# A change to a kernel

A Trainium2 kernel in Tile. Each change is traced through the code before it is run; then its result is given, and at the end why.

## The inputs

From the reference program:

~~~python
D_MODEL = 1024
BATCH = 1
SEQ = 512
DEPTH = 2
MLA_HEADS = 8
MLA_NOPE = 64
MLA_ROPE = 32
MLA_V = 64
MLA_Q_RANK = 256
MLA_KV_RANK = 128
ROPE_BASE = 10000.0
Q_BLOCK = 128
POS_MAX_OFFSET = 4096
MLSTM_HEADS = 4
MLSTM_DH = 64
MLSTM_CHUNK = 64
M_INIT = -1e30
SSD_HEADS = 4
SSD_HEADDIM = 64
SSD_GROUPS = 2
SSD_HPG = SSD_HEADS // SSD_GROUPS
SSD_STATE = 128
SSD_CONV = 5
SSD_CHUNK = 128
MLA_OUT = MLA_HEADS * MLA_V
MLSTM_W = MLSTM_HEADS * MLSTM_DH
SSD_INNER = SSD_HEADS * SSD_HEADDIM
MIX_WIDTH = MLA_OUT + MLSTM_W + SSD_INNER
SSD_CONV_DIM = SSD_INNER + 2 * SSD_GROUPS * SSD_STATE
IN_SIZES = (MLA_Q_RANK, MLA_KV_RANK, MLA_ROPE,
            MLSTM_W, MLSTM_W, MLSTM_W, MLSTM_W, 4 * MLSTM_HEADS,
            SSD_INNER, SSD_CONV_DIM, 2 * SSD_HEADS)
IN_WIDTH = sum(IN_SIZES)
N_GROUPS = 4
EXPERTS_PER_GROUP = 4
N_EXPERTS = N_GROUPS * EXPERTS_PER_GROUP
TOP_K = 2
D_EXPERT = 256
DEEPNORM_ALPHA = (2 * DEPTH) ** 0.25
DEEPNORM_BETA = (8 * DEPTH) ** -0.25
def setup_inputs(seed=0):
    out = dict(first_inputs(seed))
    for name, value in second_inputs(seed + 1).items():
        if name != "x":
            out[name + "_2"] = value
    return out
def setup_inputs(seed=0):
    import zlib
    import numpy as np
    out = dict(_drawn_inputs(seed))
    spreads = {}
    factors = {'mla_q_norm': 8.0,
     'mla_kv_norm': 8.0,
     'mlstm_norm': 6.533,
     'ssd_conv_b': 3.964,
     'ssd_d': 8.0,
     'ssd_norm': 4.462,
     'router_group_b': 5.733,
     'router_expert_b': 7.81}
    for name, (base, spread) in spreads.items():
        noise = np.random.default_rng([zlib.crc32(name.encode()), seed]).standard_normal(out[name].shape)
        drawn = base * np.exp(spread * noise) if base else spread * noise
        out[name] = __import__('jax').numpy.asarray(drawn.astype(out[name].dtype))
    for name, factor in factors.items():
        out[name] = (out[name] * factor).astype(out[name].dtype)
    return out
~~~

## The kernel

This version passes the check below. Parts that the changes do not touch are left out, as marked.

~~~python
import math
from contextlib import ExitStack, nullcontext
import numpy as np
import concourse.bass as bass
import concourse.tile as tile
from concourse import mybir
from concourse._compat import with_exitstack
from concourse.masks import make_identity
F32 = mybir.dt.float32
F16 = mybir.dt.float16
BF16 = mybir.dt.bfloat16
I32 = mybir.dt.int32
AF = mybir.ActivationFunctionType
ALU = mybir.AluOpType
AX = mybir.AxisListType
PSUM = bass.MemoryType.PSUM
DRAM = bass.MemoryType.DRAM
P = 128
T = 512
NT = 4
D = 1024
KD = 8
DEPTH = 2
AS = 16.0
NEG = -1.0e30
ALPHA = (2 * DEPTH) ** 0.25
NEXP = 16
CAP = 104
def pow2(fan_in):
    return float(2 ** round(math.log2(8.0 * math.sqrt(fan_in))))
WS_IN = pow2(1024)
WS_UQ = pow2(256)
WS_UKV = pow2(128)
WS_DN = pow2(256)
WS_FD = pow2(2816)
class Kern:
    YT = 4
    NL = 2
    EW = 3
    def __init__(self, ctx, tc, ap, out, tap=None):
        self.ctx, self.tc, self.nc, self.ap, self.out = ctx, tc, tc.nc, ap, out
        self.tap = tap or (lambda *a: None)
        p = lambda name, bufs, **k: ctx.enter_context(self.pool(name, bufs, **k))
        self.cst = p("cst", 1)
        self.wst = p("wst", 2)
        self.wsp = p("wsp", 4)
        self.xtp = p("xtp", 1)
        self.sm = p("sm", 2)
        self.ps = p("ps", 1, space=PSUM)
        self.drg = p("drg", 1, space=DRAM)
        self.xT = self.xT_tiles(self.xtp, "xT")
        self.xn = "xn"
        self.consts()
    def pool(self, name, bufs=1, **k):
        return self.tc.tile_pool(name=name, bufs=bufs, reuse_waits="tile", **k)
    def acc(self, name="acc", tag=None):
        self.turn = not getattr(self, "turn", False)
        return self.ps.tile([P, 512], F32, tag=tag or ("acc" if self.turn else "acm"), name=name, bufs=2)
    def pss(self, name="pss"):
        return self.ps.tile([P, 512], F32, tag="s", name=name, bufs=2)
    def psx(self, name="psx"):
        return self.ps.tile([P, 512], F32, tag="acm", name=name, bufs=2)
    def pso(self, name="pso", dt=F32, n=512):
        return self.ps.tile([P, n], dt, tag="o", name=name, bufs=2)
    def consts(self):
        nc, c = self.nc, self.cst
        self.idf = c.tile([P, P], F32, name="idf")
        make_identity(nc, self.idf)
        self.idh = c.tile([P, P], F16, name="idh")
        nc.vector.tensor_copy(self.idh, self.idf)
        self.idb = c.tile([P, P], BF16, name="idb")
        nc.vector.tensor_copy(self.idb, self.idf)
        with self.pool("ct", 1) as ct:
            self.masks(ct.tile([P, P], F32, name="rel"))
    def masks(self, rel):
        nc, c = self.nc, self.cst
        nc.gpsimd.iota(rel, pattern=[[1, P]], base=0, channel_multiplier=-1,
                       allow_small_or_imprecise_dtypes=True)
        self.m_lt = c.tile([P, P], F32, name="m_lt")
        nc.vector.tensor_scalar(self.m_lt, rel, 0.0, NEG, op0=ALU.is_lt, op1=ALU.mult)
        self.m_gt = c.tile([P, P], F32, name="m_gt")
        nc.vector.tensor_scalar(self.m_gt, rel, 0.0, NEG, op0=ALU.is_gt, op1=ALU.mult)
        self.m_ltb = c.tile([P, P], BF16, name="m_ltb")
        nc.vector.tensor_copy(self.m_ltb, self.m_lt)
        self.m_gtb = c.tile([P, P], BF16, name="m_gtb")
        nc.vector.tensor_copy(self.m_gtb, self.m_gt)
        sel = c.tile([8, 8], F16, name="sel0")
        nc.vector.tensor_scalar(sel, rel[:8, :8], 0.0, 256.0, op0=ALU.is_equal, op1=ALU.mult)
        self.sel = c.tile([8, 8, P], F16, name="sel")
        nc.vector.tensor_copy(self.sel, sel.unsqueeze(2).to_broadcast([8, 8, P]))
    def wstage(self, src, n, pool, bufs=2):
        st = pool.tile([P, 2048], F32, tag="wst", name="wst", bufs=bufs)
        self.nc.sync.dma_start(st[:, :n], src)
        return st
    def wpair(self, pool):
        return [pool.tile([P, 2048], F16, tag=i, name=i) for i in ("wh", "wl")]
    def wsplit(self, st, n, scale, pair, eng=None):
        nc = self.nc
        wh, wl = pair
        for a in range(0, n, 1024):
            b = min(n, a + 1024)
            nc.scalar.activation(wh[:, a:b], st[:, a:b], AF.Copy, scale=scale)
            (eng or nc.vector).scalar_tensor_tensor(wl[:, a:b], st[:, a:b], scale, wh[:, a:b],
                                                    op0=ALU.mult, op1=ALU.subtract)
        return wh, wl
    def wload(self, src, n, scale):
        return self.wsplit(self.wstage(src, n, self.wst), n, scale, self.wpair(self.wsp))
    def split(self, hi, lo, src, scale=1.0):
        nc = self.nc
        self.last_act = nc.scalar.activation(hi, src, AF.Copy, scale=scale)
        self.last_dve = nc.vector.scalar_tensor_tensor(lo, src, scale, hi, op0=ALU.mult, op1=ALU.subtract)
        return self.last_act.ins, self.last_dve.ins
    def mm3(self, out, ah, al, bh, bl, start, stop):
        mm = self.nc.tensor.matmul
        mm(out, ah, bh, start=start, stop=False)
        mm(out, ah, bl, start=False, stop=False)
        mm(out, al, bh, start=False, stop=stop)
    def rsqrt(self, name, a, n):
        nc = self.nc
        y = self.sm.tile([P, 32], F32, tag="rs_y", name=name)[:, :n]
# ... lines 121 to 134 left out
    def xT_tiles(self, pool, tag):
        return [pool.tile([P, KD, T], F16, tag=tag + i, name=tag + i) for i in "hl"]
# ... lines 137 to 164 left out
    def router(self, pool, l):
# ... lines 166 to 168 left out
        w = [pool.tile([P, KD, 20], F16, name="wr" + i) for i in "hl"]
# ... lines 170 to 182 left out
    def rms_x(self, pool, x, g):
        nc = self.nc
        xn = pool.tile([P, D], F32, tag=self.xn, name="xn", bufs=self.YT if self.xn == "yt" else 2)
# ... lines 186 to 237 left out
        ps = self.pso("mixT")
# ... lines 239 to 306 left out
    def params1(self, l):
        nc, c = self.nc, self.p1
        pr = {}
        for name, n in (("gq", 2), ("gkv", 1), ("cw", 6 * 6)):
# ... lines 311 to 317 left out
        ps = self.acc(name, tag)
# ... lines 319 to 452 left out
        L, I = rows
# ... lines 454 to 463 left out
        nc.vector.tensor_tensor(ub, I, cs_, op=ALU.subtract)
# ... lines 465 to 515 left out
        ps = self.pso("decb")
# ... lines 517 to 627 left out
        ps = self.pso("mxT")
# ... lines 629 to 635 left out
    def softmax_T(self, scores, scale, starts, halves):
        nc, out = self.nc, []
        for s in range(NT):
# ... lines 639 to 643 left out
            if halves:
                hl = self.ptile().bitcast(F16).rearrange("p (a t) -> p a t", a=2)
                nc.scalar.activation(hl[:, 0, c:], e[:, c:], AF.Copy)
                nc.vector.tensor_tensor(hl[:, 1, c:], e[:, c:], hl[:, 0, c:], op=ALU.subtract)
                e = hl
            out.append(e)
        return out
    def values(self, pool, tag, nh, d, h0, h1):
# ... lines 652 to 691 left out
    def ssd_conv(self, b, pr, xh, xl, cC, cD, sd, u):
        nc, p1, p2 = self.nc, self.q1, self.p2
        cw = pr["cw"].rearrange("p (b k) -> p b k", b=6)
# ... lines 695 to 703 left out
        nc.scalar.activation(y, xp[:, 0:T], AF.Identity, scale=cw[:, b, 0:1], bias=cw[:, b, 5:6])
        for k in range(1, 5):
            nc.vector.scalar_tensor_tensor(y, xp[:, k:k + T], cw[:, b, k:k + 1], y,
                                           op0=ALU.mult, op1=ALU.add)
        th = p2.tile([P, T], F32, tag="tmp", name="cvt", bufs=2)
        nc.scalar.activation(th, y, AF.Tanh, scale=0.5)
        dst = y if b < 2 else sd["bc"][:, b - 2]
        nc.vector.scalar_tensor_tensor(dst, th, 1.0, y, op0=ALU.add, op1=ALU.mult)
# ... lines 712 to 720 left out
    def ssd_gate(self, xh, xl, cC, sd, u):
        nc, p2, sz = self.nc, self.p2, sd["sz"]
        for t in range(NT):
# ... lines 724 to 729 left out
            th = p2.tile([P, 256], F32, tag="zth", name="zth")
            nc.scalar.activation(th, ps[:, :256], AF.Tanh, scale=0.5 * u)
            nc.vector.scalar_tensor_tensor(sz[:, t, :], th, 1.0, ps[:, :256], op0=ALU.add, op1=ALU.mult)
# ... lines 733 to 744 left out
        ps = self.pss("diag")
# ... lines 746 to 789 left out
        ps = self.blocks(B, C)
# ... lines 791 to 882 left out
        ps, c, U = self.psx("mlU"), 0, {}
# ... lines 884 to 900 left out
        ps = self.blocks(k[i][r], q[i][r])
# ... lines 902 to 971 left out
    def moe(self, l, cur):
        nc, tc = self.nc, self.tc
        with ExitStack() as es:
            mp = es.enter_context(self.pool("mp", 1))
            m2 = es.enter_context(self.pool("m2", 2))
# ... lines 977 to 996 left out
            msk = mp.tile([P, NT, NEXP], F32, name="msk")
            cmb = mp.tile([P, NT, NEXP], F32, name="cmb")
            mskh = mp.tile([P, NT, NEXP], F16, name="mskh")
# ... lines 1000 to 1023 left out
            for t in range(NT):
                for t2 in range(t + 1):
                    nc.tensor.matmul(ps[:, NEXP * t:NEXP * (t + 1)], self.tri if t2 == t else self.ones_h,
                                     mskh[:, t2], start=t2 == 0, stop=t2 == t)
            pos = mp.tile([P, NT, NEXP], F32, name="pos")
            nc.vector.tensor_copy(pos, ps[:, :NT * NEXP].rearrange("p (t e) -> p t e", t=NT))
            inb = mp.tile([P, NT, NEXP], F32, name="inb")
            nc.vector.scalar_tensor_tensor(inb, pos, float(CAP), msk, op0=ALU.is_lt, op1=ALU.mult)
            ovf = mp.tile([P, NT, NEXP], F32, name="ovf")
# ... lines 1033 to 1041 left out
            posm = mp.tile([P, NT, NEXP], F32, name="posm")
            nc.vector.scalar_tensor_tensor(posm, pos, 1.0, inb, op0=ALU.add, op1=ALU.mult)
            nc.vector.tensor_scalar(posm, posm, -1.0, None, op0=ALU.add)
            def onehots(e0):
                ohs = m2.tile([P, 2 * T], F16, tag="ohs", name="ohs")[:, :NT * 2 * CAP]
                ohs = ohs.rearrange("p (t e c) -> p t e c", t=NT, e=2)
                for e in range(2):
                    for t in range(NT):
                        nc.vector.tensor_scalar(ohs[:, t, e], self.iota_h[:, :CAP], posm[:, t, e0 + e:e0 + e + 1], None,
                                                op0=ALU.is_equal)
                return ohs
            def select(ohs, e):
                xt = [m2.tile([P, KD, P], F16, tag="xgt%d" % i, name="xgt%d" % i)[:, :, :CAP] for i in range(2)]
                for h in range(2):
                    for i in range(2):
                        ps = (self.pso, self.psx)[i]("sel")
                        for k in range(4):
                            c = (4 * h + k) * P
                            for t in range(NT):
                                nc.tensor.matmul(ps[:, k * CAP:(k + 1) * CAP], cur["xrow"][t][:, i, c:c + P], ohs[:, t, e],
                                                 start=t == 0, stop=t == NT - 1)
                        (nc.scalar.copy, nc.vector.tensor_copy)[i](xt[i][:, 4 * h:4 * h + 4],
                                                                   ps[:, :4 * CAP].rearrange("p (k t) -> p k t", k=4))
# ... lines 1065 to 1067 left out
            V = mp.tile([P, NT, NEXP, 5], F16, name="V")
            nc.gpsimd.memset(V[:, :, :, 4], 1.0)
            nc.vector.tensor_copy(V[:, :, :, 0], self.tok.unsqueeze(2).to_broadcast([P, NT, NEXP]))
            cr = mp.tile([P, NT, NEXP], F32, name="cr")
# ... lines 1072 to 1077 left out
            cov = mp.tile([P, NEXP, NT], F32, name="cov")
# ... lines 1079 to 1088 left out
            def stage(n):
                while len(st) < min(n, 3 * NEXP):
# ... lines 1091 to 1095 left out
            def fetch(n, eng=None):
                while len(ws) < min(n, 3 * NEXP):
                    c = len(ws)
                    stage(c + 1)
                    ws.append(self.wsplit(st[c], 2048, WS_IN if c % 3 < 2 else WS_DN, keep(c), eng))
            def front(e, xt):
                return self.expert_in(lambda i: ws[3 * e + i], lambda k: (xt[0][:, k], xt[1][:, k]))
            fetch(2 * self.EW)
            stage(11)
            fetch(8)
            stage(13)
            sidx = mp.tile([P, 2, NEXP], I32, name="sidx")
            cw = mp.tile([P, NEXP], F32, name="cwt")
            row = mp.tile([P, NEXP], F32, name="row")
            def slots(e0, ohs):
                eg = slice(e0, e0 + 2)
                ps = self.pss("slots")
                for e in range(2):
                    for t in range(NT):
                        nc.tensor.matmul(ps[:CAP, 5 * e:5 * e + 5], ohs[:, t, e], V[:, t, e0 + e],
                                         start=t == 0, stop=t == 3)
                sl = m2.tile([P, 2, 5], F32, tag="sl", name="sl")[:CAP]
                nc.vector.tensor_copy(sl, ps[:CAP, :10].rearrange("p (e c) -> p e c", e=2))
                nc.vector.tensor_copy(sidx[:CAP, 0, eg], sl[:, :, 0])
                nc.vector.tensor_scalar(sl[:, :, 4], sl[:, :, 4], -1024.0, 1024.0, op0=ALU.mult, op1=ALU.add)
                nc.vector.tensor_tensor(row[:CAP, eg], sl[:, :, 4], sl[:, :, 0], op=ALU.add)
                nc.vector.tensor_copy(sidx[:CAP, 1, eg], row[:CAP, eg])
                nc.vector.tensor_tensor(cw[:CAP, eg], sl[:, :, 3], sl[:, :, 2], op=ALU.add)
                nc.vector.tensor_tensor(cw[:CAP, eg], cw[:CAP, eg], sl[:, :, 1], op=ALU.add)
                return nc.vector.tensor_scalar(cw[:CAP, eg], cw[:CAP, eg], 0.5 * us * us / 4096.0, None, op0=ALU.mult)
            def feats(xg):
                xt, n = [], xg.shape[0]
                for i in range(2):
                    pt = self.pso("xgT", F16, 1024)
                    for k in range(KD):
                        nc.tensor.transpose(pt[:, k * n:(k + 1) * n], xg[:, i * D + k * P:i * D + (k + 1) * P],
                                            self.idh[:n, :n])
                    s = m2.tile([P, KD, P], F16, tag="xgt%d" % i, name="xgt%d" % i)[:, :, :n]
                    nc.scalar.copy(s, pt[:, :KD * n].rearrange("p (k t) -> p k t", k=KD))
                    xt.append(s)
                return xt
            def gather(e):
                xg = self.xg.tile([P, 2 * D], F16, tag="xg", name="xg")[:CAP]
                nc.gpsimd.indirect_dma_start(out=xg, out_offset=None, in_=xr_d,
                                             in_offset=bass.IndirectOffsetOnAxis(ap=sidx[:CAP, 0, e:e + 1], axis=0))
                xgs[e] = xg
            def back(e, h):
                dn = ws[3 * e + 2]
                if e < NEXP - self.NL:
                    yt = m2.tile([P, D], F32, tag="yt", name="yt", bufs=self.YT)[:CAP]
                    def put(n, py):
                        nc.scalar.activation(yt[:, n * 512:(n + 1) * 512], py, AF.Copy, scale=1.0 / (AS * WS_DN))
                    self.expert_out(h, dn, put)
                    nc.gpsimd.indirect_dma_start(out=cur["res"], in_=yt, in_offset=None,
                                                 out_offset=bass.IndirectOffsetOnAxis(ap=sidx[:CAP, 1, e:e + 1], axis=0),
                                                 bounds_check=T - 1, oob_is_err=False, compute_op=ALU.add)
                    return
                y = self.ew[0].tile([P, 2, D], F16, tag="wst", name="y", bufs=3)[:CAP]
                oht = m2.tile([P, 2 * T], F16, tag="ohs", name="oht")[:CAP, :T]
                nc.vector.tensor_scalar(oht, self.iota_h[:CAP], row[:CAP, e:e + 1], None, op0=ALU.is_equal)
                def put(n, py):
                    s = slice(n * 512, (n + 1) * 512)
                    self.split(y[:, 0, s], y[:, 1, s], py, 1.0 / WS_DN)
                self.expert_out(h, dn, put)
                ys.append((oht, y))
            last = slots(0, ohs)
            xgs = {}
            gather(1)
            slots(2, onehots(2))
            ps = [p for p in front(0, xt[0])][0]
            with tc.issue_after(last.ins):
                fetch(9)
            gather(2)
            gather(3)
            xt.append(feats(xgs[1]))
            slots(4, onehots(4))
            ys, mx = [], []
            fetch(9)
            for e in range(NEXP):
                if e + 4 < NEXP:
                    gather(e + 4)
                if e + 2 < NEXP:
# ... lines 1178 to 1185 stand in the diff
                if e == NEXP - 2:
                    self.overflow(l, m2, oi, cov, xr_d, feats, mx)
                ps = nps
                if e % 2 == 0 and e + 6 < NEXP:
                    slots(e + 6, onehots(e + 6))
                if e == NEXP - self.NL - 1:
                    for t in range(NT):
                        x = self.xg.tile([P, D], F32, tag="xg", name="mx")
                        nc.gpsimd.dma_start(x, cur["res"][t * P:(t + 1) * P])
                        mx.append(x)
            self.xT = self.xT_tiles(self.xtp, "xT")
            nx = self.begin("mix1", l + 1) if l + 1 < DEPTH else self.begin("mix2", 0)
            gain = self.norm_gain(nx, self.ew[1], "wl")
            self.xn = "yt"
            g, b = self.ln_rows(self.ew[1], "ln2", l, nx["kind"], 1.0 / AS, "wh")
            for t, x in enumerate(mx):
                ps2 = []
                for h in range(2):
                    hs = slice(h * 512, (h + 1) * 512)
                    ps = (self.psx, self.pss)[h]("ysum")
                    ps2.append(ps)
                    for i, (oht, y) in enumerate(ys):
                        for j in range(2):
                            nc.tensor.matmul(ps, oht[:, t * P:(t + 1) * P], y[:, j, hs],
                                             start=i + j == 0, stop=False)
                    nc.tensor.matmul(ps, self.ida, x[:, hs], start=False, stop=True)
                with tc.issue_after(done[t == 1]) if t else nullcontext():
                    done = self.layernorm(x, ps2, 1.0 / AS, g, b)
                self.finish(nx, m2, t, x, gain)
                if t == 0:
                    first = self.last_dve.ins
            nx["after"] = (done[1], self.last_act.ins)
            nx["first"] = first
            self.xn = "xn"
            return nx
    def expert_in(self, gu, xk, tag="acc"):
        ps = self.acc("gu", tag)
        for k in range(KD):
            hi, lo = xk(k)
            if k == 0:
                ps = ps[:hi.shape[1]]
            if k % 4 == 0:
                wh, wl = gu(k // 4)
            s = slice((k % 4) * 512, (k % 4 + 1) * 512)
            self.mm3(ps, hi, lo, wh[:, s], wl[:, s], k == 0, k == KD - 1)
            if k == 3:
                yield ps
    def expert_mid(self, m2, ps, c):
        nc = self.nc
        us = 1.0 / (AS * WS_IN)
        n = ps.shape[0]
        th = m2.tile([P, 256], F32, tag="eth", name="eth")[:n]
        nc.scalar.activation(th, ps[:, :256], AF.Tanh, scale=0.5 * us)
        nc.vector.scalar_tensor_tensor(th, th, 1.0, ps[:, :256], op0=ALU.add, op1=ALU.mult)
        nc.vector.scalar_tensor_tensor(th, th, c, ps[:, 256:], op0=ALU.mult, op1=ALU.mult)
        pt = self.pss("hT")
        for k in range(2):
            nc.tensor.transpose(pt[:, k * n:(k + 1) * n], th[:, k * P:(k + 1) * P], self.idf[:n, :n])
        hh = m2.tile([P, 2, P], F16, tag="ehh", name="ehh")[:, :, :n]
        hl = m2.tile([P, 2, P], F16, tag="ehl", name="ehl")[:, :, :n]
        return hh, hl, self.split(hh, hl, pt[:, :2 * n].rearrange("p (k t) -> p k t", k=2), AS)
    def expert_out(self, h, dn, put):
        for n in range(2):
            py = self.acc("ey", "acm")[:h[0].shape[2]]
            for k in range(2):
                s = slice(k * 1024 + n * 512, k * 1024 + (n + 1) * 512)
                self.mm3(py, h[0][:, k], h[1][:, k], dn[0][:, s], dn[1][:, s], k == 0, k == 1)
            put(n, py)
    def overflow(self, l, m2, oi, cov, rows, feats, sums):
        nc, tc = self.nc, self.tc
        n = nc.values_load(oi[:1, :1], min_val=0, max_val=2 * T)
        with tc.If(n > 0):
            with tc.For_i(0, NEXP, 1) as e:
                def load(src, scale):
                    w = [self.wsp.tile([P, 2048], F16, tag="w" + i, name="wo") for i in "hl"]
                    for h in (slice(0, D), slice(D, 2 * D)):
                        st = m2.tile([P, D], F32, tag="yt", name="wos", bufs=self.YT)
                        nc.sync.dma_start(st, src[:, h])
                        self.split(w[0][:, h], w[1][:, h], st, scale)
                    return w
                for t, x in enumerate(sums):
                    c = m2.tile([P, 1], F32, tag="ovc", name="ovc")
                    nc.vector.tensor_copy(c, cov[:, bass.ds(e, 1), t])
                    r = m2.tile([P, 2 * D], F16, tag="yt", name="ro", bufs=self.YT)
                    nc.sync.dma_start(r, rows[t * P:(t + 1) * P])
                    xt = feats(r)
                    def put(h, ps):
                        xs = x[:, h * 512:(h + 1) * 512]
                        nc.vector.scalar_tensor_tensor(xs, ps, 1.0 / (AS * WS_DN), xs, op0=ALU.mult, op1=ALU.add)
                    for ps in self.expert_in(lambda i: load(self.ap["w_gu"][l, e, i], WS_IN),
                                             lambda k: (xt[0][:, k], xt[1][:, k]), "acm"):
                        pass
                    h = self.expert_mid(m2, ps, c)
                    self.expert_out(h, load(self.ap["w_dn"][l, e], WS_DN), put)
    def rope2_tables(self):
        c = self.cst
        self.cs2 = c.tile([P, NT, 2, 32], F32, name="cs2")
        self.nc.sync.dma_start(self.cs2, self.ap["c_rope2"])
    def mixer2(self, l, cur):
        nc, tc = self.nc, self.tc
        with ExitStack() as es:
            b0 = es.enter_context(self.pool("b0", 1))
            self.mT = self.xT_tiles(b0, "mT")
            with self.pool("p2", 2) as self.p2, self.pool("b1", 1) as self.b1:
                self.ptp, self.npt = self.p2, (9, 2)
                self.mix2(l, cur)
            nx = self.begin("ffn2", l)
            self.proj_out(l, "w_out_2", cur, nx)
            return nx
    def mix2(self, l, cur):
        nc, b1 = self.nc, self.b1
        xh, xl = cur["xT"]
        u = 1.0 / (AS * WS_IN)
        gq = b1.tile([P, 6, 64], F32, name="qkg")
        self.bcast_row(gq.rearrange("p a b -> p (a b)"), self.ap["qk_g"][l], 384)
        co = self.cs2[:, :, 0, :]
        si = self.cs2[:, :, 1, :]
        def table(i):
            A = b1.tile([P, NT, 2, 64], F32, tag="tA", name="tA%d" % i, bufs=2)
            B = b1.tile([P, NT, 2, 64], F32, tag="tB", name="tB%d" % i, bufs=2)
            for j in range(2):
                if i < 3:
                    g1 = gq[:, 2 * i + j, 0:32].unsqueeze(1).to_broadcast([P, NT, 32])
                    g2 = gq[:, 2 * i + j, 32:64].unsqueeze(1).to_broadcast([P, NT, 32])
                    nc.gpsimd.tensor_tensor(A[:, :, j, 0:32], co, g1, op=ALU.mult)
                    nc.gpsimd.tensor_tensor(A[:, :, j, 32:64], co, g2, op=ALU.mult)
                    nc.gpsimd.tensor_tensor(B[:, :, j, 32:64], si, g1, op=ALU.mult)
                    nc.vector.scalar_tensor_tensor(B[:, :, j, 0:32], si, -1.0, g2, op0=ALU.mult, op1=ALU.mult)
                else:
                    nc.gpsimd.tensor_copy(A[:, :, j, 0:32], co)
                    nc.gpsimd.tensor_copy(A[:, :, j, 32:64], co)
                    nc.gpsimd.tensor_copy(B[:, :, j, 32:64], si)
                    nc.vector.tensor_scalar(B[:, :, j, 0:32], si, -1.0, None, op0=ALU.mult)
            return A, B
        def load(i):
            return [self.wload(self.ap["w2"][l, i, h], 2048, WS_IN) + (4,) for h in range(2)]
        def values(ch, nh, tag, h0, ps="acc"):
            v = self.values(b1, tag, nh, 512 // nh, h0, nh)
            return v, lambda t: self.put_values(v, t, self.tm_gemm(xh, xl, ch, 512, t, "gV2", ps), u)
        ti = table(3)
        w0 = load(0)
        with self.tc.issue_after(cur["first"]) if "first" in cur else nullcontext():
            v, vput = values(load(3), 8, "vv", 4, "acm")
        lag = 2 if "first" in cur else NT
        iq = self.qk_heads(xh, xl, w0, ti, False, True, u, lambda t: vput(t - lag) if t >= lag else None)
        wi = [self.wload(self.ap["w2i"][l], KD * 72, WS_IN) + (8,)]
        iw = b1.tile([P, NT, 8], F32, name="iw")
        ik = self.idx_key(xh, xl, wi, ti, u, iw)
        for t in range(NT - lag, NT):
            vput(t)
        sc = self.idx_scores(iq, ik, iw)
        qk_m = self.qk_heads(xh, xl, load(2), table(0), True, False, u)
        td = table(1)
        qk_0 = self.qk_heads(xh, xl, load(4), td, True, False, u)
        self.attend(qk_m, 4, v, range(4), None,
                    lambda h, o: self.put_head(h // 2, h, o))
        lam, sub = self.diff_lambda(l)
        dv, vput = values(load(6), 4, "dv", 4)
        for t in range(NT):
            vput(t)
        def dput(h, ot):
            i, m = divmod(h, 2)
            for half, o in enumerate(ot):
                o3 = o[:, :260].rearrange("p (t d) -> p t d", t=2)
                r = self.sm.tile([P, 2, 1], F32, tag="rcp", name="rcpd")
                nc.vector.reciprocal(r, o3[:, :, 128:129])
                if m == 0 and half == 0:
                    self.mo = b1.tile([P, NT, P], F32, tag="mo", name="mo")
                dst = self.mo[:, 2 * half:2 * half + 2]
                if m == 0:
                    nc.vector.tensor_tensor(dst, o3[:, :, :128], r.to_broadcast([P, 2, P]), op=ALU.mult)
                else:
                    nc.vector.tensor_scalar(r, r, lam, None, op0=ALU.mult)
                    for j in range(2):
                        nc.vector.scalar_tensor_tensor(dst[:, j], o3[:, j, :128], r[:, j], dst[:, j],
                                                       op0=ALU.mult, op1=ALU.add)
# ... lines 1362 to 1406 left out
    def rope(self, ra, ps, tab, t, na, nh):
        nc = self.nc
        A, B = tab
        x = ps.rearrange("p (a h d) -> p a h d", a=na, h=nh)
        rb = self.p2.tile([P, 512], F32, tag="rb", name="rb")[:, :na * nh * 64]
        rb4 = rb.rearrange("p (a h d) -> p a h d", a=na, h=nh)
        bc = lambda v, a, b: v[:, t, 0:na, a:b].unsqueeze(2).to_broadcast([P, na, nh, b - a])
# ... lines 1414 to 1527 left out
    def attend(self, qk, nh, v, vs, mask, put):
# ... lines 1529 to 1531 left out
        mx = p2.tile([P, NT, nh], F32, tag="mx2", name="mx2")
        for h in range(nh):
# ... lines 1534 to 1543 left out
        mrow = self.max_rows(mx, nh)
        for h in range(nh):
            r = slice(64 * (h % 2), 64 * (h % 2) + 64)
            def scores(s, ps, c):
# ... lines 1548 to 1550 left out
                nc.tensor.matmul(ps, self.sel[:nh, h, :], mrow[:nh, c:], start=False, stop=False)
# ... lines 1552 to 1568 left out
    def ffn2(self, l, cur):
        nc, tc = self.nc, self.tc
        with ExitStack() as es:
            fp = es.enter_context(self.pool("fp", 1))
            f2 = es.enter_context(self.pool("f2", 2))
            hh = fp.tile([P, 22, T], F16, name="fhh")
            hl = fp.tile([P, 22, T], F16, name="fhl")
            xh, xl = cur["xT"]
            us = 1.0 / (AS * WS_IN)
            for c in range(11):
# ... lines 1579 to 1585 left out
                for j in range(2):
# ... lines 1587 to 1592 left out
                    th = f2.tile([P, T], F32, tag="fth", name="fth")
                    nc.scalar.activation(th, pg, AF.Tanh, scale=0.5 * us)
                    nc.vector.scalar_tensor_tensor(th, th, 1.0, pg, op0=ALU.add, op1=ALU.mult)
                    nc.vector.tensor_tensor(th, th, pu, op=ALU.mult)
                    self.split(hh[:, f], hl[:, f], th, 0.5 * us * us * AS)
# ... lines 1598 to 1604 left out
            def mm(ps, w, k0, ks, t):
                for k in range(ks):
                    f = k0 + k
                    self.mm3(ps, hh[:, f, t * P:(t + 1) * P], hl[:, f, t * P:(t + 1) * P],
# ... lines 1609 to 1651 left out
def prepare(inp):
# ... lines 1653 to 1678 left out
    cw=[]
    for l in range(DEPTH):
        w=np.concatenate([i["ssd_conv_w"][l],i["ssd_conv_b"][l][None]],0)
        cw.append(w.reshape(6,6,128).transpose(2,1,0).reshape(128,36))
    o["p1_cw"]=np.stack(cw)
# ... lines 1684 to 1729 left out
~~~

## The check

Each version is built for the chip and then run in the instruction-level simulator with its race detector on. The run must end, and the outputs must be finite and agree with the reference within bounds. A version can fail by a data race, a semaphore race, a deadlock, NaN or inf, wrong values, a read of memory that it has not written, or a refusal by the build. The simulator fills memory that was never written with NaN and refuses most reads of bytes that still belong to an earlier tile. Tile gives a tile its slot at its first write; tiles of one tag take their slots in the order in which the code first writes them, while other ready work may be reordered; a deadlock over slots is found when the kernel is built. The race detector takes semaphore waits and drains, with what follows from them, as order. Queue order serves between TensorE's matmuls and transposes, except in the row-tile case below; on another engine it does not order a compute instruction's write after an earlier compute instruction's read, whatever the distance. It also counts as data races, when nothing orders them, two engines on one PSUM bank and 32-partition quadrant, reads included; two matmuls from different row tiles of one tiling mode into one bank and quadrant; and two Pool instructions in which different Q7 cores both read or both write the same 16 partitions, the cores being counted from each operand's start partition. A wait on an engine's compute instruction covers its earlier compute instructions. Most reads of SBUF or PSUM bytes last written under another tensor's name are refused, padding included.

## Change 1, to the kernel above

~~~diff
--- before.py
+++ after.py
@@ -1178,8 +1178,10 @@
                     xt.append(feats(xgs[e + 2]))
                 f = front(e + 1, xt[e + 1]) if e + 1 < NEXP else iter(())
                 nps = next(f, None)
-                h = self.expert_mid(m2, ps, cw[:CAP, e:e + 1])
+                h = self.expert_mid(m2, ps, cw[:CAP, e:e + 1]) if e < NEXP - 1 else nh
                 next(f, None)
+                if e == NEXP - 2:
+                    nh = self.expert_mid(m2, nps, cw[:CAP, e + 1:e + 2])
                 back(e, h)
                 with tc.issue_after(h[2][0]), tc.issue_after(h[2][1]):
                     fetch(3 * (e + 3) + 1 if e else 10)
~~~

### Trace

1. The single hunk is in `moe`'s expert loop. At `e == 15` the `expert_mid` call gives way to `h = nh`. At `e == 14`, after the second `next(f, None)`, `nh = self.expert_mid(m2, nps, cw[:CAP, 15:16])` is added. It touches m2 tags `eth`, `ehh`, `ehl` (2 slots each), PSUM tag `s` (2 banks) and an `acc` bank. `back`, `fetch`, `overflow` keep their places.

2. Is `nps` complete when the added call reads it? `expert_in` yields at `if k == 3: yield ps`. The first `next` runs k=0..3 and the second runs k=4..7, the last with `stop=True`, then the generator ends. The added line stands after that second `next`, so all 24 matmuls for expert 15 precede the Tanh in program order. Tile draws the dependency. Closed.

3. Name by trip. e=0: `h` comes from `expert_mid`, and the `nh` line is skipped. e=13: the same. e=14: `h` is expert 14's, `nh` expert 15's. e=15: `f = iter(())`, `nps` is None, and the conditional picks `nh` without touching `ps`. `back(15, nh)` receives the tuple shape it had before. Closed.

4. Who writes `cw[:CAP, 15]`? `slots(e + 6, ...)` runs on even e with e+6<16; e=8 gives `slots(14, ...)`, whose `eg` is 14:16. That is six trips before e=14. Rows `:CAP` match `ps[:hi.shape[1]]`, 104 rows. Closed.

5. The `issue_after` at e=15 now names expert 15's earlier split instructions. `fetch(3 * (e + 3) + 1)` is capped at 48: e=13 asks for 49 and completes the list. At e=14 and e=15 the loop body is empty, so no edge arises. Closed.

6. `ehh`/`ehl` slots at e=14. Expert 14's pair holds one slot. Expert 15's needs the slot of expert 13, whose last readers are the matmuls of `back(13)`, traced one trip earlier. Both then live together through `back(14)`: two tiles, two slots. `eth` ends within each call. PSUM `s`: `hT` of 14 is read by its `split` before `hT` of 15 needs more than the second bank. `acc`: ps 14 and ps 15 occupy two banks, and no third is requested. No cycle here.

7. The move does extend a life. `overflow` at `e == NEXP - 2` is traced after the added call, and `back(15)` after `overflow`. Expert 15's `ehh` and `ehl` are therefore held across the `If` and `For_i`, where the body calls `self.expert_mid(m2, ps, c)` for four tiles under the same two-slot tags. Can the body starve? First-write order is ehh14, ehh15, ov0, ov1, ov2, ov3. ov0 takes the slot of ehh14 once `back(14)`'s matmuls have read it; they are traced before the block. ov1 finds one slot held by ehh15, whose reader lies after the block. The other becomes free when `expert_out` of ov0 has read it, and that stands inside the body before ov1. Slots come from a free pool rather than a fixed rotation, so ov1, ov2 and ov3 each reuse that one slot in turn. A rotation would hand ov1 the held slot and form a cycle; that is the remaining risk.

8. The reverse direction: could the body overwrite `nh`? Its tiles have no release before `back(15)`'s matmuls, so their slot is not in the pool. On later loop trips the addresses are the same ones. Other values already cross this block (`ys` of expert 14, `mx`), so a tile may outlive it.

9. Ordering on engines. The added transposes sit on TensorE between expert 15's matmuls and `expert_out(14)`; their bank is tag `s`, while `expert_out` writes `acm`. The Trainium skill's PSUM page makes two engines on one bank and quadrant an error; different tiles have different banks, and Tile orders accesses within one. VectorE's `th * ps` has one PSUM input, as before. Operands and shapes are those of earlier trips.

10. Arithmetic is unchanged: expert 15 uses the same ps, weight column and scales, and `overflow` adds into `mx`, which `nh` does not read. The riskiest access is the held `ehh`/`ehl` pair across `overflow`, closed by the inner `self.expert_out(h, load(...), put)` that frees the other slot on each trip. A slot deadlock is the residual doubt; a pass is the forecast.

Verdict before the run: it passes the check (chance of passing: 70 in 100).

### Result

The version deadlocked.

~~~text
DeadlockException: Deadlock detected!
Tile wst_6455 (needed by I-6456, InstDMACopy from kernel.py::93) is waiting for a slot of tag 'wst' (without tag= or offset=, a tile's tag is its name) of pool 'wst' (bufs=2); all of that tag's slots are held by wst_6315, wst_6323.
Tile ehh_5710 (needed by I-5619, BassTileConditionalBlock from kernel.py::1259) is waiting for a slot of tag 'ehh' (without tag= or offset=, a tile's tag is its name) of pool 'm2' (bufs=2); only 1 of that tag's slots is held (by ehh_5580), but this control-flow block can't start until as many are free as its body uses.
If the tiles on a line above must be live at the same time, raise bufs= for their tag or give some of them another tag.
  line 1728, in kernel: with tile.TileContext(nc) as tc:
~~~

## Trying a fix

The message's second line says that ehh_5710, wanted by the conditional block from line 1259 (likely `tc.If` in `overflow`), cannot get its slots: ehh_5580 holds one of two, and the block starts only when as many are free as its body uses. Its body calls `expert_mid` for four tiles, hence both slots. The added `nh = self.expert_mid(...)` writes expert 15's pair before the block, and `back(15, nh)` reads it after. Block and release wait on each other; step 7's reuse inside the body never starts. `ehl` has the same fault. The `wst` line, with wst_6455 behind wst_6315 and wst_6323, is likely a consequence. Expert 15's pair needs storage the block does not claim. `oht` fills half of its `ohs` tile, so the other half serves without new SBUF.

~~~diff
--- before.py
+++ after.py
@@ -1152,5 +1152,6 @@
                     return
                 y = self.ew[0].tile([P, 2, D], F16, tag="wst", name="y", bufs=3)[:CAP]
-                oht = m2.tile([P, 2 * T], F16, tag="ohs", name="oht")[:CAP, :T]
+                oht = spare if e == NEXP - 1 else m2.tile([P, 2 * T], F16, tag="ohs", name="oht")
+                oht = oht[:CAP, :T]
                 nc.vector.tensor_scalar(oht, self.iota_h[:CAP], row[:CAP, e:e + 1], None, op0=ALU.is_equal)
                 def put(n, py):
@@ -1182,5 +1183,7 @@
                 next(f, None)
                 if e == NEXP - 2:
-                    nh = self.expert_mid(m2, nps, cw[:CAP, e + 1:e + 2])
+                    spare = m2.tile([P, 2 * T], F16, tag="ohs", name="spare")
+                    nh = self.expert_mid(m2, nps, cw[:CAP, e + 1:e + 2],
+                                         spare[:, T:].rearrange("p (a k t) -> p a k t", a=2, k=2))
                 back(e, h)
                 with tc.issue_after(h[2][0]), tc.issue_after(h[2][1]):
@@ -1233,5 +1236,5 @@
             if k == 3:
                 yield ps
-    def expert_mid(self, m2, ps, c):
+    def expert_mid(self, m2, ps, c, pair=None):
         nc = self.nc
         us = 1.0 / (AS * WS_IN)
@@ -1244,6 +1247,9 @@
         for k in range(2):
             nc.tensor.transpose(pt[:, k * n:(k + 1) * n], th[:, k * P:(k + 1) * P], self.idf[:n, :n])
-        hh = m2.tile([P, 2, P], F16, tag="ehh", name="ehh")[:, :, :n]
-        hl = m2.tile([P, 2, P], F16, tag="ehl", name="ehl")[:, :, :n]
+        if pair is None:
+            hh = m2.tile([P, 2, P], F16, tag="ehh", name="ehh")[:, :, :n]
+            hl = m2.tile([P, 2, P], F16, tag="ehl", name="ehl")[:, :, :n]
+        else:
+            hh, hl = pair[:, 0, :, :n], pair[:, 1, :, :n]
         return hh, hl, self.split(hh, hl, pt[:, :2 * n].rearrange("p (k t) -> p k t", k=2), AS)
     def expert_out(self, h, dn, put):
~~~

With expert 15 in `spare`, both `ehh` and both `ehl` slots drain through `back(14)` before the block. The upper 512 elements hold exactly 2 * 2 * 128 values, and `oht` keeps the lower 512. The two `ohs` slots go to `spare` and expert 14's `oht`, and the printed overflow body takes none. SBUF does not grow. The remaining risk is that the `wst` wait is a separate cycle, or that another resource hidden by the first fault crosses the block. Chance of passing: 84 in 100.

The patched version passed the check.

The pass confirms that keeping expert 15's pair off `ehh` and `ehl` lets the block start, and that the `wst` wait was no separate cycle. It does not test `ehl` alone, and the patched version was not run on a chip. The patch cures the fault and keeps the early `expert_mid`. It gives up an `ohs` slot from that call on, before `oht` needs it. The printed code shows no other place to mend.

## Why change 1 failed

Tile schedules an `If` as a discrete unit, so the slots its body's new tiles take must be free before it starts. The held pair cannot be freed first: the `py` tiles of `back(15)` have tag `acm`, which the body also writes, and tiles of one tag are first written in code order. Before the change, `expert_mid` for expert 15 was traced after `overflow`, and expert 14's pair was read before it.

On a chip. The build stops while the instructions are being ordered, so no program exists and nothing reaches a chip.

The trace in hindsight. Step 7 went wrong. It found the right place, then closed it with "Slots come from a free pool rather than a fixed rotation, so ov1, ov2 and ov3 each reuse that one slot in turn." That assumed that tiles inside the `If` obtain slots one by one as at top level. The exact count rule is printed only in the message, but the code showed a tag of two slots used in the body and held across it.

Step 8 drew comfort from `ys` and `mx` crossing the block. The crossing `ys` tiles, `y` and `oht`, have tags `wst` and `ohs`, and the `mx` tiles have tag `xg`. The printed body takes no new tile of these tags from those pools and only adds into the `mx` tiles in place, so the comparison did not apply. The patched version makes it apply, by giving the pair the tag `ohs`. Step 10 repeated the false closing of step 7.

To carry over. When a change moves a tile's first write ahead of a Tile control-flow block and leaves its reader after it, check whether the block's body uses the same tag: the block waits for all the slots its body's new tiles take before it starts, and the held one may not be released until after it.
